# A change to a kernel

A Trainium2 kernel in Tile for eight cores. Each change is traced through the code before it is run; then its result is given, and at the end why.

## The inputs

From the reference program:

~~~python
D_MODEL = 1024
BATCH = 1
SEQ = 1024
DEPTH = 1
CHUNK = 64
N_MEM = 256
HEAD_DIM = 64
D_MIX = D_MODEL
FOX_HEADS = D_MIX // 2 // HEAD_DIM
CHK_HEADS = D_MIX // 2 // HEAD_DIM
D_FOX = FOX_HEADS * HEAD_DIM
D_CHK = CHK_HEADS * HEAD_DIM
LEFT_CHUNKS = 8
BAND = (LEFT_CHUNKS + 1) * CHUNK
MAX_REL = 128
N_REL = 2 * MAX_REL + 1
Q_BLOCK = 128
MEM_HEADS = 4
MEM_HEAD_DIM = D_MODEL // MEM_HEADS
D_FF = 4 * D_MODEL
EPS = 1e-6
D_IN = 3 * D_FOX + FOX_HEADS + 3 * D_CHK
kernel_name = 'hybrid_fox_chunkrel_memxattn_block'
_drawn_inputs = setup_float32
def setup_float32(seed: int = 0) -> dict:
    key = jax.random.key(0)
    ks = jax.random.split(key, 24)
    f32 = jnp.float32
    def w(k, shape, fan_in):
        return jax.random.normal(k, shape, f32) * fan_in ** -0.5
    def gain(k, n):
        return 1.0 + 0.05 * jax.random.normal(k, (DEPTH, n), f32)
    return {
        'x': jax.random.normal(ks[0], (BATCH, SEQ, D_MODEL), f32),
        'mem': jax.random.normal(ks[1], (BATCH, N_MEM, D_MODEL), f32),
        'w_in': w(ks[2], (DEPTH, D_MODEL, D_IN), D_MODEL),
        'b_fgt': 3.0 + 0.1 * jax.random.normal(ks[3], (DEPTH, FOX_HEADS), f32),
        'rel_bias': 0.2 * jax.random.normal(ks[4], (DEPTH, CHK_HEADS, N_REL), f32),
        'g_fox_out': gain(ks[5], D_FOX),
        'g_chk_out': gain(ks[6], D_CHK),
        'w_out': w(ks[7], (DEPTH, D_MIX, D_MODEL), D_MIX),
        'g_mix_pre': gain(ks[8], D_MODEL),
        'g_mix_post': gain(ks[9], D_MODEL),
        'g_mem_kv': gain(ks[10], D_MODEL),
        'w_mq': w(ks[11], (DEPTH, D_MODEL, D_MODEL), D_MODEL),
        'w_mk': w(ks[12], (DEPTH, D_MODEL, D_MODEL), D_MODEL),
        'w_mv': w(ks[13], (DEPTH, D_MODEL, D_MODEL), D_MODEL),
        'w_mo': w(ks[14], (DEPTH, D_MODEL, D_MODEL), D_MODEL),
        'g_mem_pre': gain(ks[15], D_MODEL),
        'g_mem_post': gain(ks[16], D_MODEL),
        'w_ff1': w(ks[17], (DEPTH, D_MODEL, D_FF), D_MODEL),
        'w_ff2': w(ks[18], (DEPTH, D_FF, D_MODEL), D_FF),
        'g_ff_pre': gain(ks[19], D_MODEL),
        'g_ff_post': gain(ks[20], D_MODEL),
    }
def setup_float32(seed=0):
    import zlib
    import numpy as np
    out = dict(_drawn_inputs(seed))
    spreads = {}
    factors = {}
    for name, (base, spread) in spreads.items():
        noise = np.random.default_rng([zlib.crc32(name.encode()), seed]).standard_normal(out[name].shape)
        drawn = base * np.exp(spread * noise) if base else spread * noise
        out[name] = __import__('jax').numpy.asarray(drawn.astype(out[name].dtype))
    for name, factor in factors.items():
        out[name] = (out[name] * factor).astype(out[name].dtype)
    return out
def setup_inputs():
    return {k: jnp.asarray(v).astype(jnp.bfloat16) for k, v in setup_float32(0).items()}
~~~

## The kernel

This version passes the check below. Lines that stand in the diff are not repeated here, as marked.

~~~python
import contextlib
import concourse.bass as bass
from concourse import mybir
from concourse.replica_groups import PhysicalAddress, get_dma_mask_from_physical, logical_to_physical_core_id
BF = mybir.dt.bfloat16
F32 = mybir.dt.float32
ACT = mybir.ActivationFunctionType
ALU = mybir.AluOpType
AX = mybir.AxisListType
EPS = 1e-6
NEG = -1e30
GROUPS = [list(range(8))]
def input_shard_spec():
    ab = ("core_a", "core_b")
    full = ("core_a", "core_b", "hbm")
    return {
        "mem": (None, "hbm", None),
        "w_mq": (None, None, ab),
        "w_mk": (None, None, ab),
        "w_mv": (None, None, ab),
        "w_mo": (None, ab, None),
        "rel_bias": (None, full, None),
        "b_fgt": (None, full),
    }
def kernel(tc, ins, outs):
    nc = tc.nc
    V, S, PE, G, SP = nc.vector, nc.scalar, nc.tensor, nc.gpsimd, nc.sync
    x = ins["x"][0]
    w_in = ins["w_in"][0].rearrange("(t p) c -> p t c", p=128)
    out = outs[0][0]
    S.preload_act_table_set("natural_log_exp_and_others")
    stack = contextlib.ExitStack()
    ET = mybir.EngineType
    with stack:
        stack.enter_context(tc.manual_schedule())
# ... lines 36 to 42 stand in the diff
            return big.tile(shape, dt, name=name, offset=off)
# ... lines 44 to 52 stand in the diff
        xs = [at(O_AB + 16 * K + 2 * K * i, [128, 1024], BF, "xt%d" % i) for i in range(8)]
        xT = at(O_AB, [128, 8, 1024], BF, "xT")
        for i in range(8):
            SP.dma_start(out=xs[i][:], in_=x[i * 128:(i + 1) * 128, :])
        gr = c([40, 128], BF, "gr")
        S.dma_start(out=gr[0:8, :], in_=ins["g_mix_pre"][0].rearrange("(t p) -> t p", p=128))
        trow = c([1, 257], BF, "trow")
        S.dma_start(out=trow[:], in_=ins["rel_bias"][0])
        pid = SP.partition_id()
        W = at(O_E, [128, 8, 386], BF, "W")
        for g in (0, 1, 2):
            SP.dma_start(out=W[:, :, g * 128:g * 128 + 64], in_=w_in[:, :, bass.ds(pid * 64 + g * 512, 64)])
            SP.dma_start(out=W[:, :, g * 128 + 64:g * 128 + 128], in_=w_in[:, :, bass.ds(pid * 64 + 1544 + g * 512, 64)])
            if g == 2:
                SP.dma_start(out=W[:, :, 384:385], in_=w_in[:, :, bass.ds(pid + 1536, 1)], allow_slow_non_contiguous=True)
        brow = c([128, 1], BF, "brow")
        SP.dma_start(out=brow[:], in_=ins["b_fgt"][0].partition_broadcast(128))
        epsc = c([128, 1], F32, "epsc")
        V.memset(epsc[:], EPS)
        ident = c([128, 128], BF, "ident")
        J = c([128, 128], BF, "J")
        Mf = c([128, 128], BF, "Mf")
        H4 = c([128, 128], BF, "H4")
        tri = c([128, 128], F32, "tri")
        ones = c([128, 128], F32, "ones")
        onec = c([128, 1], BF, "onec")
        o8 = c([128, 8], F32, "o8")
        ex = c([128, 9], F32, "ex")
        text = c([1, 400], BF, "text")
        gc = c([128, 8], F32, "gc")
        gc2 = c([128, 24], F32, "gc2")
        t256 = c([1, 1], F32, "t256")
        Hk = c([128, 256], BF, "Hk")
        ssq = c([128, 8], F32, "ssq")
        rs = c([128, 8], F32, "rs")
        dg = [c([128, 128], BF, "dg%d" % i) for i in range(6)]
        tdr = nc.dram_tensor("tdr", [1, 400], BF)
        o = O_T
        fqT = at(o, [128, 1024], BF, "fqT"); o += 2 * K
# ... lines 92 to 105 stand in the diff
        G.affine_select(out=ident[:], in_=ident[:], pattern=[[-1, 128]], compare_op=ALU.not_equal, fill=1.0, base=0, channel_multiplier=1)
        V.memset(text[:], 0.0)
        G.memset(J[:], 0.0)
        G.affine_select(out=J[:], in_=J[:], pattern=[[1, 128]], compare_op=ALU.not_equal, fill=1.0, base=-127, channel_multiplier=1)
        G.memset(Mf[:], 0.0)
        G.affine_select(out=Mf[:], in_=Mf[:], pattern=[[1, 128]], compare_op=ALU.is_ge, fill=NEG, base=-127, channel_multiplier=1)
        G.memset(H4[:], 0.0)
# ... lines 113 to 119 stand in the diff
            S.activation(out=o_, in_=o_, func=ACT.Exp, scale=-0.5)
        def sumsq(i):
            if i % 2 == 0 or i == 7:
                S.activation(out=junka[:], in_=xs[i][:], func=ACT.Square, scale=1.0 / 32, accum_out=ssq[:, i:i + 1])
            else:
                V.scalar_tensor_tensor(out=junkv[:], in0=xs[i][:], scalar=1.0 / 1024, in1=xs[i][:],
                                       op0=ALU.mult, op1=ALU.mult, accum_out=ssq[:, i:i + 1])
        def rsx(i):
            rsq(rs[:, i:i + 2], ssq[:, i:i + 2], epsc[:])
        def xpose(i):
            V.tensor_scalar(out=dg[i % 6][:], in0=ident[:], scalar1=rs[:, i:i + 1], scalar2=None, op0=ALU.mult)
            for h in range(2):
                tp = pl_()
                for d in range(4):
                    PE.matmul(tp[:, d * 128:(d + 1) * 128], lhsT=xs[i][:, (h * 4 + d) * 128:(h * 4 + d + 1) * 128], rhs=dg[i % 6][:], start=True, stop=True)
                tps[i, h] = tp
        tps = {}
        def xevac(i):
            for h in range(2):
                (S.copy if h else V.tensor_copy)(out=xT[:, h * 4:h * 4 + 4, i * 128:(i + 1) * 128], in_=tps[i, h][:].rearrange("p (t s) -> p t s", t=4))
        gps = plt()
        PE.transpose(gps[:, 0:8], gr[0:8, :], ident[0:8, 0:8])
        sumsq(0); sumsq(1)
        V.tensor_copy(t256[:], trow[0:1, 256:257])
        V.tensor_scalar(out=text[0:1, 0:257], in0=trow[:], scalar1=t256[:], scalar2=None, op0=ALU.subtract)
        V.tensor_copy(gc[:], gps[:, 0:8])
        G.dma_start(out=tdr[:, :], in_=text[:])
        rsx(0)
        sumsq(2); sumsq(3)
        xpose(0); xpose(1)
        rsx(2)
        xpose(2); xpose(3)
        sumsq(4); sumsq(5)
        xevac(0); xevac(1)
        sumsq(7)
        rsx(4)
        sumsq(6)
        xevac(2); xevac(3)
        xpose(4); xpose(5)
        rsx(6)
        xevac(4)
        xpose(6); xpose(7)
        xevac(5); xevac(6); xevac(7)
        G.dma_start(out=Hk[:], in_=bass.AP(tdr, 1, [[1, 128], [1, 256]]))
        gb = gc[:].unsqueeze(2)
        for g in range(3):
            w_ = 129 if g == 2 else 128
            G.tensor_tensor(out=W[:, :, g * 128:g * 128 + w_], in0=W[:, :, g * 128:g * 128 + w_], in1=gb.to_broadcast([128, 8, w_]), op=ALU.mult)
# ... lines 168 to 188 stand in the diff
        wmv = at(o, [128, 8, 256], BF, "wmv"); o += 4 * K
        wmq = at(o, [128, 8, 256], BF, "wmq"); o += 4 * K
        wmo = at(o, [128, 2, 1024], BF, "wmo"); o += 4 * K
        mT = at(o, [128, 8, 128], BF, "mT"); o += 2 * K
        kT = at(o, [128, 2, 128], BF, "kT"); o += 512
        vT = at(o, [128, 2, 128], BF, "vT"); o += 512
        wqT = at(o, [128, 2, 1024], BF, "wqT"); o += 4 * K
        assert o <= O_E + 32 * K
        ab = at(O_E + 32 * K, [128, 2048], BF, "ab")
        SP.dma_start(out=memt[:], in_=ins["mem"][0])
        for t_, nm in ((wmk, "w_mk"), (wmq, "w_mq"), (wmv, "w_mv"), (wmo, "w_mo")):
# ... lines 200 to 209 stand in the diff
        for nm in ("g_mix_post", "g_mem_post", "g_ff_pre", "g_ff_post"):
            t_ = c([128, 1024], BF, "b" + nm)
            SP.dma_start(out=t_[:], in_=ins[nm][0].partition_broadcast(128))
            grow[nm] = t_
        ffl = []
        ffo = [O_W1 + 8 * K * k for k in range(8)] + [O_E + 8 * K * k for k in range(4)] + [O_WO, O_WO + 8 * K, O_AB, O_AB + 8 * K]
        def ffload(k, after=None):
            t_ = at(ffo[k], [128, 4096], BF, "ff%d" % k)
            if k < 8:
                d = SP.dma_start(out=t_[:].rearrange("p (t n) -> p t n", t=8),
                                 in_=ins["w_ff1"][0].rearrange("(t p) n -> p t n", p=128)[:, :, k * 512:(k + 1) * 512])
            else:
                kk = k - 8
                d = SP.dma_start(out=t_[:].rearrange("p (a n) -> p a n", a=4),
                                 in_=ins["w_ff2"][0][kk * 512:(kk + 1) * 512, :].rearrange("(a p) n -> p a n", p=128))
            if len(ffl) >= 2:
                dep(d, ffl[-2][1], "pace")
            if after is not None:
                dep(d, after, "hold")
            ffl.append((t_, d))
        fl = c([128, 8], F32, "fl")
        def vproj(j0):
            ps = pl_()
            for k in range(2):
                j = j0 + k
                for t in range(8):
                    PE.matmul(ps[:, k * 256:k * 256 + 129], lhsT=xT[:, t, j * 128:(j + 1) * 128], rhs=W[:, t, 256:385],
# ... lines 237 to 243 stand in the diff
            for t in range(8):
                PE.matmul(ps[:], lhsT=W[:, t, g * 128:(g + 1) * 128], rhs=xT[:, t, cols], start=(t == 0), stop=(t == 7))
            if g == 0:
                V.tensor_scalar(out=cqT[0:64, cols], in0=ps[64:128, :], scalar1=0.125, scalar2=None, op0=ALU.mult)
                V.tensor_scalar(out=fqT[0:64, cols], in0=ps[0:64, :], scalar1=0.125, scalar2=None, op0=ALU.mult)
            else:
                S.copy(out=ckT[0:64, cols], in_=ps[64:128, :])
                S.copy(out=fkT[0:64, cols], in_=ps[0:64, :])
        bcol = c([128, 1], F32, "bcol")
        fb = c([128, 8], F32, "fb")
        fe = c([128, 8], F32, "fe")
        lf = c([128, 8], F32, "lf")
        nc8 = c([128, 8], F32, "nc8")
        def gate1():
            V.tensor_copy(bcol[:], brow[:])
            V.tensor_scalar(out=fb[:], in0=fl[:], scalar1=bcol[:], scalar2=None, op0=ALU.add)
            V.scalar_tensor_tensor(out=fe[:], in0=fb[:], scalar=-1.0, in1=fb[:], op0=ALU.mult, op1=ALU.max)
            S.activation(out=fe[:], in_=fe[:], func=ACT.Exp, scale=-1.0)
            S.activation(out=fe[:], in_=fe[:], func=ACT.Ln, bias=1.0)
        def gate2():
            V.scalar_tensor_tensor(out=lf[:], in0=fb[:], scalar=0.0, in1=fe[:], op0=ALU.min, op1=ALU.subtract)
            V.tensor_tensor_scan(out=ex[:, 1:9], data0=o8[:], data1=lf[:], initial=0.0, op0=ALU.mult, op1=ALU.add)
        def gate3():
            cps = pl_()
            PE.matmul(cps[:, 0:8], lhsT=tri[:], rhs=lf[:], start=True, stop=False)
            PE.matmul(cps[:, 0:8], lhsT=ones[:], rhs=ex[:, 0:8], start=False, stop=True)
            V.tensor_scalar(out=nc8[:], in0=cps[:, 0:8], scalar1=-1.0, scalar2=None, op0=ALU.mult)
            V.tensor_copy(zk[:, :, 64], nc8[:])
            V.tensor_tensor(out=nc8[:], in0=nc8[:], in1=zk[:, :, 64], op=ALU.subtract)
            V.tensor_copy(zk[:, :, 65], nc8[:])
            V.tensor_tensor(out=zk[:, :, 66], in0=nc8[:], in1=zk[:, :, 65], op=ALU.subtract)
        def gate4():
            for h in range(2):
                ps = pl_()
# ... lines 278 to 369 stand in the diff
            rsq(mss[:], mss[:], epsc[:])
            V.tensor_scalar(out=dg[0][:], in0=ident[:], scalar1=mss[:], scalar2=None, op0=ALU.mult)
        def mem1():
            gps = plt()
            PE.transpose(gps[:, 0:24], gr2[0:24, :], ident[0:24, 0:24])
            V.tensor_copy(gc2[:], gps[:, 0:24])
            for h in range(2):
                tp = pl_()
                for d in range(4):
                    dd_ = h * 4 + d
                    PE.matmul(tp[:, d * 128:(d + 1) * 128], lhsT=memt[:, dd_ * 128:(dd_ + 1) * 128], rhs=dg[0][:], start=True, stop=True)
                V.tensor_tensor(out=mT[:, h * 4:h * 4 + 4, :], in0=tp[:].rearrange("p (t s) -> p t s", t=4),
                                in1=gc2[:, h * 4:h * 4 + 4].unsqueeze(2).to_broadcast([128, 4, 128]), op=ALU.mult)
        def memkv(wt, dst):
            ps = pl_()
            for e in range(2):
                for t in range(8):
                    PE.matmul(ps[:, e * 128:(e + 1) * 128], lhsT=wt[:, t, e * 128:(e + 1) * 128], rhs=mT[:, t, :], start=(t == 0), stop=(t == 7))
            S.copy(out=dst[:].rearrange("p a b -> p (a b)"), in_=ps[:, 0:256])
        def memq(e):
            tp = plt()
            for d in range(8):
                PE.transpose(tp[:, d * 128:(d + 1) * 128], wmq[:, d, e * 128:(e + 1) * 128], ident[:])
            (S.copy if e else V.tensor_copy)(out=wqT[:, e, :], in_=tp[:])
        def memA(h):
            ps = pl_()
            for d in range(4):
                for e in range(2):
                    dd_ = h * 4 + d
                    PE.matmul(ps[:, d * 128:(d + 1) * 128], lhsT=wqT[:, e, dd_ * 128:(dd_ + 1) * 128], rhs=kT[:, e, :], start=(e == 0), stop=(e == 1))
            V.scalar_tensor_tensor(out=ab[:, h * 512:(h + 1) * 512].rearrange("p (t m) -> p t m", t=4), in0=ps[:].rearrange("p (t m) -> p t m", t=4), scalar=1.0 / 16,
                                   in1=gc2[:, 8 + h * 4:12 + h * 4].unsqueeze(2).to_broadcast([128, 4, 128]), op0=ALU.mult, op1=ALU.mult)
        def memB(hf):
            ps = pl_()
# ... lines 404 to 434 stand in the diff
                PE.matmul(ps[:, 0:w], lhsT=ident[:], rhs=src, start=True, stop=True)
# ... lines 436 to 545 stand in the diff
        def norm0(st, eps, name):
            ste = c([128, 1], F32, name + "e")
            V.tensor_tensor(out=ste[:], in0=st[:, 0:1], in1=eps, op=ALU.add)
            return ste
        def norm1(st, ste, name):
            rr = c([128, 1], F32, name)
            S.activation(out=rr[:], in_=st[:, 1:2], func=ACT.Ln, bias=ste[:])
            S.activation(out=rr[:], in_=rr[:], func=ACT.Exp, scale=-0.5)
            return rr
        def xpre(resb):
            tp = [pl_(), pl_()]
            for d in range(8):
                PE.matmul(tp[d // 4][:, (d % 4) * 128:(d % 4 + 1) * 128], lhsT=resb[:, d * 128:(d + 1) * 128], rhs=ident[:], start=(d % 4 == 0), stop=False)
            return tp
        def xposed(tp, tgt, rr, dst):
            S.activation(out=dd[:], in_=ident[:], func=ACT.Copy, scale=rr[:])
            for d in range(8):
                PE.matmul(tp[d // 4][:, (d % 4) * 128:(d % 4 + 1) * 128], lhsT=tgt[:, d * 128:(d + 1) * 128], rhs=dd[:], start=False, stop=(d % 4 == 3))
            V.tensor_copy(dst[:, 0:4, :], tp[0][:].rearrange("p (t s) -> p t s", t=4))
            S.copy(out=dst[:, 4:8, :], in_=tp[1][:].rearrange("p (t s) -> p t s", t=4))
        st1 = c([128, 2], F32, "st1")
        for hf in range(2):
            V.scalar_tensor_tensor(out=tt[:, H[hf]], in0=pf[hf][:], scalar=rf[:], in1=pc[:, H[hf]], op0=ALU.mult, op1=ALU.add)
            S.activation(out=junka[:, H[hf]], in_=tt[:, H[hf]], func=ACT.Square, scale=1.0 / 32, accum_out=st1[:, hf:hf + 1])
        tp1 = xpre(xo)
        warm(3, wo[:, 0, 0:512])
        ste = norm0(st1, epsc[:], "rr1")
        for hf in range(2):
            V.tensor_tensor(out=tg[:, H[hf]], in0=tt[:, H[hf]], in1=grow["g_mix_post"][:, H[hf]], op=ALU.mult)
        rr1 = norm1(st1, ste, "rr1")
        xposed(tp1, tg, rr1, x1T)
        m1 = c([128, 2], F32, "m1")
        for hf in range(2):
            V.scalar_tensor_tensor(out=x1[:, H[hf]], in0=tg[:, H[hf]], scalar=rr1[:], in1=xo[:, H[hf]], op0=ALU.mult, op1=ALU.add)
            S.activation(out=junka[:, H[hf]], in_=x1[:, H[hf]], func=ACT.Square, scale=1.0 / 32, accum_out=m1[:, hf:hf + 1])
# ... lines 581 to 587 stand in the diff
            pl = pl_()
            for d in range(8):
# ... lines 590 to 616 stand in the diff
        for k in range(12, 16):
            ffload(k)
        x2 = at(O_AB + 16 * K, [128, 1024], F32, "x2")
        x2T = at(O_AB + 20 * K, [128, 8, 128], BF, "x2T")
        aT = at(O_AB + 22 * K, [128, 32, 128], BF, "aT")
        tg3 = at(O_AB + 30 * K, [128, 1024], BF, "tg3")
        st2 = c([128, 2], F32, "st2")
        for hf in range(2):
            S.activation(out=junka[:, H[hf]], in_=pmo[hf][:], func=ACT.Square, scale=1.0 / 32, accum_out=st2[:, hf:hf + 1])
            V.tensor_tensor(out=tg2[:, H[hf]], in0=pmo[hf][:], in1=g2f[:, H[hf]], op=ALU.mult)
            if hf == 0:
                ste = norm0(st2, epsc[:], "rr2")
        warm(3, x1b[:, 0:512])
        rr2 = norm1(st2, ste, "rr2")
        xposed(tp2, tg2, rr2, x2T)
        for hf in range(2):
            V.scalar_tensor_tensor(out=x2[:, H[hf]], in0=pmo[hf][:], scalar=rr2[:], in1=grow["g_mem_post"][:, H[hf]], op0=ALU.mult, op1=ALU.mult)
        G.tensor_tensor(out=x2[:], in0=x2[:], in1=x1[:], op=ALU.add)
        m2 = c([128, 1], F32, "m2")
        S.activation(out=junka[:], in_=x2[:], func=ACT.Square, scale=1.0 / 32, accum_out=m2[:])
        e2 = c([128, 1], F32, "e2")
        V.tensor_scalar(out=e2[:], in0=m2[:], scalar1=EPS, scalar2=None, op0=ALU.add)
        V.tensor_tensor(out=e2[:], in0=e2[:], in1=e2[:], op=ALU.mult)
        V.tensor_scalar(out=e2[:], in0=e2[:], scalar1=EPS, scalar2=None, op0=ALU.mult)
        rls = [at(o_rl + 2 * K * k, [128, 512], F32, "rl%d" % k) for k in range(2)]
        for b in range(8):
            ps = pl_()
            for k in range(4):
                for d in range(8):
                    PE.matmul(ps[:, k * 128:(k + 1) * 128], lhsT=ffl[b][0][:, d * 512 + k * 128:d * 512 + (k + 1) * 128], rhs=x2T[:, d, :], start=(d == 0), stop=(d == 7))
            rl = rls[b % 2]
            S.activation(out=rl[:], in_=ps[:], func=ACT.Relu)
            V.tensor_tensor(out=aT[:, b * 4:(b + 1) * 4, :].rearrange("p a c -> p (a c)"), in0=rl[:], in1=ps[:], op=ALU.mult)
        py = [pl_(), pl_()]
        st3 = c([128, 2], F32, "st3")
        oall = at(O_W1, [128, 8, 1024], BF, "oall")
        G.memset(oall[:], 0.0)
        with tc.collective(replica_groups=GROUPS, shared_outs=[oall[:]], sems=2) as cc:
            order = [(f, hf) for f in range(24) for hf in range(2)] + [(f, hf) for hf in range(2) for f in range(24, 32)]
            for f, hf in order:
                PE.matmul(py[hf][:], lhsT=aT[:, f, :], rhs=ffl[8 + f // 4][0][:, (f % 4) * 1024 + hf * 512:(f % 4) * 1024 + (hf + 1) * 512],
                          start=(f == 0), stop=(f == 31))
            for hf in range(2):
                S.activation(out=junka[:, H[hf]], in_=py[hf][:], func=ACT.Square, scale=1.0 / 32, accum_out=st3[:, hf:hf + 1])
                V.tensor_tensor(out=tg3[:, H[hf]], in0=py[hf][:], in1=grow["g_ff_post"][:, H[hf]], op=ALU.mult)
                if hf == 0:
                    ste = norm0(st3, e2[:], "rr3")
            rr3 = norm1(st3, ste, "rr3")
            for hf in range(2):
                V.scalar_tensor_tensor(out=ob[:, H[hf]], in0=tg3[:, H[hf]], scalar=rr3[:], in1=x2[:, H[hf]], op0=ALU.mult, op1=ALU.add)
            for arm in tc.SwitchCoreId([ET.Pool], n=256):
                rank = arm.logical % 8
                if rank == 0:
                    cc.wait_entry_barrier(synchronizes=[oall[:]])
                    for hf in range(2):
                        cc.wait_inc(cc.sems[hf], 80, acquire=[oall[:, :, H[hf]]])
                else:
                    root = logical_to_physical_core_id(arm.logical - rank, arm.node_id_4)
                    pa_ = PhysicalAddress.from_phys(root, node_id=arm.node_id_4)
                    for hf in range(2):
                        cc.remote_dma(oall[:, rank, H[hf]], ob[:, H[hf]], remote_sem=cc.sems[hf], pid=pa_.pnc, routing_id=pa_.rid,
                                      dma_engine_mask=get_dma_mask_from_physical(arm.pa.phys, root))
        rows = out.rearrange("(r p) n -> p r n", p=128)
        SP.dma_start(out=rows[:, 0, :], in_=ob[:])
        for hf in range(2):
            SP.dma_start(out=rows[:, 1:8, H[hf]], in_=oall[:, 1:8, H[hf]])
~~~

## The check

Each version is built for the chip and then run in the instruction-level simulator with its race detector on. The run must end, and the outputs must be finite and agree with the reference within bounds. A version can fail by a data race, a semaphore race, a deadlock, NaN or inf, wrong values, a read of memory that it has not written, or a refusal by the build. The simulator fills memory that was never written with NaN and refuses most reads of bytes that still belong to an earlier tile. Tile gives a tile its slot at its first write; tiles of one tag take their slots in the order in which the code first writes them, while other ready work may be reordered; a deadlock over slots is found when the kernel is built. The race detector takes semaphore waits and drains, with what follows from them, as order. Queue order serves between TensorE's matmuls and transposes, except in the row-tile case below; on another engine it does not order a compute instruction's write after an earlier compute instruction's read, whatever the distance. It also counts as data races, when nothing orders them, two engines on one PSUM bank and 32-partition quadrant, reads included; two matmuls from different row tiles of one tiling mode into one bank and quadrant; and two Pool instructions in which different Q7 cores both read or both write the same 16 partitions, the cores being counted from each operand's start partition. A wait on an engine's compute instruction covers its earlier compute instructions. Most reads of SBUF or PSUM bytes last written under another tensor's name are refused, padding included.

## Change 1, to the kernel above

~~~diff
--- before.py
+++ after.py
@@ -36,7 +36,15 @@
         pool = lambda name, bufs=1, **kw: stack.enter_context(tc.tile_pool(name=name, bufs=bufs, **kw))
         cst = pool("cst")
         big = pool("big")
-        psl = pool("psl", bufs=8, space=bass.MemoryType.PSUM)
+        PS = {}
+        pstack = contextlib.ExitStack()
+        stack.push(pstack)
+        def psum(**kinds):
+            pstack.close()
+            PS.clear()
+            for nm, (bufs, key) in kinds.items():
+                PS[key] = (nm, pstack.enter_context(tc.tile_pool(name=nm, bufs=bufs, space=bass.MemoryType.PSUM, reuse_waits="tile")))
+        psum(pse=(8, 1))
         K = 1024
         O_AB, O_E, O_WO, O_W1, O_T = 0, 32 * K, 68 * K, 84 * K, 148 * K
         def at(off, shape, dt, name):
@@ -44,9 +52,11 @@
         def c(shape, dt, name):
             return cst.tile(shape, dt, name=name)
         def pl_():
-            return psl.tile([128, 512], F32, name="pl")
+            return PS[1][1].tile([128, 512], F32, name="pl")
         def plt():
-            return psl.tile([128, 1024], BF, name="plt", tag="pl")
+            return PS[1][1].tile([128, 1024], BF, name="plt", tag="pl")
+        def pl2():
+            return PS[2][1].tile([128, 1024], F32, name="pl2")
         def dep(a, b, why):
             tc.add_manual_dep(a.ins, b.ins.name,
                               mybir.DependencyInfo(mybir.DependencyClass.Sync, mybir.DependencyReason.DATA), reason=why)
@@ -92,14 +102,13 @@
         fkT = at(o, [128, 1024], BF, "fkT"); o += 2 * K
         cqT = at(o, [128, 1024], BF, "cqT"); o += 2 * K
         ckT = at(o, [128, 1024], BF, "ckT"); o += 2 * K
-        va = at(o, [128, 8, 4, 64], BF, "va"); o += 4 * K
+        va = at(o, [128, 8, 2, 64], BF, "va"); o += 2 * K
         zk = at(o, [128, 8, 67], BF, "zk"); o += 1152
         junkv = at(o, [128, 1024], BF, "junkv")
-        o_ys = o; o += 2 * K
-        rcs = [at(o + 2 * K * k, [128, 512], F32, "rc%d" % k) for k in range(2)]; o += 4 * K
-        pts = [at(o + K * k, [128, 512], BF, "pt%d" % k) for k in range(6)]; o += 6 * K
-        yf = at(o, [128, 12, 128], BF, "yf"); o += 3 * K
-        yc = at(o, [128, 12, 128], BF, "yc"); o += 3 * K
+        o_p = o; o += 12 * K
+        ysr = at(o, [128, 2, 8, 64], BF, "ysr"); o += 2 * K
+        yr = at(o, [128, 2, 8, 64], BF, "yr"); o += 2 * K
+        yT = at(o, [128, 2, 4, 128], BF, "yT"); o += 2 * K
         pc = at(o, [128, 1024], F32, "pc"); o += 4 * K
         junka = at(o, [128, 1024], BF, "junka"); o += 2 * K
         G.memset(ident[:], 0.0)
@@ -113,7 +122,7 @@
         G.memset(H4[64:128, 64:128], NEG)
         G.memset(tri[:], 1.0)
         G.affine_select(out=tri[:], in_=tri[:], pattern=[[1, 128]], compare_op=ALU.is_ge, fill=0.0, base=0, channel_multiplier=-1)
-        G.memset(ckT[64:65, :], -1.0)
+        G.memset(ckT[64:65, :], 0.0)
         G.memset(cqT[64:65, :], 0.0)
         def rsq(o_, i_, eps, scale=1.0):
             S.activation(out=o_, in_=i_, func=ACT.Ln, bias=eps, scale=scale)
@@ -168,21 +177,17 @@
         G.memset(Hk[0:64, 0:64], NEG)
         G.memset(o8[:], 1.0)
         G.memset(ex[:], 0.0)
-        G.memset(va[:, :, 1::2, :], 1.0)
         G.memset(ones[:], 1.0)
         G.memset(zk[:], 0.0)
         G.memset(fkT[64:96, :], 0.0)
         G.memset(fqT[64:96, :], 1.0)
-        G.memset(fqT[96:97, :], 0.0)
-        G.memset(fkT[96:97, :], -1.0)
         G.memset(onec[:], 1.0)
         g2f = c([128, 1024], BF, "g2f")
         gr2 = c([40, 128], BF, "gr2")
         for k, nm in enumerate(["g_mem_kv", "g_mem_pre"]):
             SP.dma_start(out=gr2[k * 8:(k + 1) * 8, :], in_=ins[nm][0].rearrange("(t p) -> t p", p=128))
         for m, nm in enumerate(["g_fox_out", "g_chk_out"]):
-            SP.dma_start(out=gr2[16 + 4 * m:20 + 4 * m, :].rearrange("s (a p) -> s a p", a=2),
-                         in_=ins[nm][0].rearrange("(a s p) -> s a p", a=2, s=4))
+            SP.dma_start(out=gr2[16 + 4 * m:20 + 4 * m, :], in_=ins[nm][0].rearrange("(t p) -> t p", p=128))
         o = O_E + 6400
         memt = at(o, [128, 1024], BF, "memt"); o += 2 * K
         wmk = at(o, [128, 8, 256], BF, "wmk"); o += 4 * K
@@ -200,10 +205,7 @@
             SP.dma_start(out=t_[:], in_=ins[nm][0].rearrange("(t p) c -> p t c", p=128))
         wo = at(O_WO, [128, 8, 1024], BF, "wo")
         wsrc = ins["w_out"][0]
-        for m in range(2):
-            for a in range(2):
-                SP.dma_start(out=wo[a * 64:(a + 1) * 64, m * 4:(m + 1) * 4, :],
-                                           in_=wsrc[m * 512 + a * 256:m * 512 + (a + 1) * 256, :].rearrange("(s p) n -> p s n", p=64))
+        SP.dma_start(out=wo[:], in_=wsrc.rearrange("(s p) n -> p s n", p=128))
         xo = c([128, 1024], BF, "xo")
         SP.dma_start(out=xo[:], in_=x[bass.ds(pid * 128, 128), :])
         grow = {}
@@ -237,7 +239,7 @@
                               start=(t == 0), stop=(t == 7))
             pv = ps[:].rearrange("p (k c) -> p k c", k=2)
             S.copy(out=fl[:, j0:j0 + 2], in_=pv[:, :, 128])
-            S.copy(out=va[:, j0:j0 + 2, 0::2, :], in_=pv[:, :, 0:128].rearrange("p k (a c) -> p k a c", a=2))
+            S.copy(out=va[:, j0:j0 + 2, :, :], in_=pv[:, :, 0:128].rearrange("p k (a c) -> p k a c", a=2))
         def qkproj(g, h):
             cols = slice(h * 512, (h + 1) * 512)
             ps = pl_()
@@ -278,92 +280,70 @@
                 for k in range(4):
                     PE.matmul(ps[0:67, k * 128:(k + 1) * 128], lhsT=zk[:, 4 * h + k, :], rhs=ident[:], start=True, stop=True)
                 S.copy(out=fkT[64:67, h * 512:(h + 1) * 512], in_=ps[64:67, :])
-        mxf = c([128, 8], BF, "mxf")
-        mxc = c([128, 8], BF, "mxc")
-        mx2 = c([128, 16, 2], BF, "mx2")
-        def rowmax(mx, t, base, n, qt, kt, kk, extra):
-            cuts = [(0, n)] if n <= 512 else [(0, n - 512), (n - 512, n)]
-            for i, (c0, c1) in enumerate(cuts):
-                ps = pl_()
+        psum(pss=(2, 2), pso=(4, 1))
+        ptp = [at(o_p + 2 * K * k, [128, 1024], BF, "pq%d" % k) for k in range(3)]
+        ptt = [at(o_p + 6 * K + 2 * K * k, [128, 1024], BF, "pt%d" % k) for k in range(3)]
+        nmx = {k: c([128, 8], F32, "nmx" + k) for k in "fc"}
+        den = {k: c([128, 8], F32, "den" + k) for k in "fc"}
+        cnt = {"p": 0, "t": 0}
+        live = {}
+        accs = {}
+        def lo_of(kind, t):
+            return max(0, t - 4) if kind == "c" else 0
+        def smx(kind, t):
+            lo = lo_of(kind, t)
+            n = (t + 1 - lo) * 128
+            if kind == "c":
+                qt, kt, kk = cqT, ckT, 65
+                extra = [(n - 128, Hk[:, 0:128])]
+                if t >= 1:
+                    extra.append((n - 256, Hk[:, 128:256]))
+                if t >= 4:
+                    extra.append((0, H4[:]))
+            else:
+                qt, kt, kk = fqT, fkT, 67
+                extra = [(n - 128, Mf[:])]
+            ps = pl2()
+            for c0 in range(0, n, 512):
+                c1 = min(n, c0 + 512)
                 ex_ = [e for e in extra if c0 <= e[0] < c1]
-                PE.matmul(ps[:, 0:c1 - c0], lhsT=qt[0:kk, t * 128:(t + 1) * 128], rhs=kt[0:kk, base + c0:base + c1], start=True, stop=not ex_)
+                PE.matmul(ps[:, c0:c1], lhsT=qt[0:kk, t * 128:(t + 1) * 128], rhs=kt[0:kk, lo * 128 + c0:lo * 128 + c1], start=True, stop=not ex_)
                 for q, e in enumerate(ex_):
-                    PE.matmul(ps[:, e[0] - c0:e[0] - c0 + 128], lhsT=e[1], rhs=J[:], start=False, stop=(q == len(ex_) - 1))
-                dst = mx[:, t:t + 1] if len(cuts) == 1 else mx2[:, t + (8 if mx is mxc else 0), i:i + 1]
-                V.reduce_max(out=dst, in_=ps[:, 0:c1 - c0], axis=AX.X)
-            if t == 7:
-                a = 12 if mx is mxc else 4
-                V.reduce_max(out=mx[:, 4:8], in_=mx2[:, a:a + 4, :], axis=AX.X)
-        def fmax(t):
-            n = (t + 1) * 128
-            rowmax(mxf, t, 0, n, fqT, fkT, 97, [(n - 128, Mf[:])])
-        def cmax(t):
-            lo = max(0, t - 4)
-            n = (t + 1 - lo) * 128
-            extra = [(n - 128, Hk[:, 0:128])]
-            if t >= 1:
-                extra.append((n - 256, Hk[:, 128:256]))
-            if t >= 4:
-                extra.append((0, H4[:]))
-            rowmax(mxc, t, lo * 128, n, cqT, ckT, 65, extra)
-        def mrow(mx, dst, row, g):
-            ps = pl_()
-            for k in range(4):
-                t = 4 * g + k
-                PE.matmul(ps[:, k * 128:(k + 1) * 128], lhsT=mx[:, t:t + 1].to_broadcast([128, 128]), rhs=ident[:], start=True, stop=True)
-            S.copy(out=dst[row:row + 1, g * 512:(g + 1) * 512], in_=ps[row:row + 1, :])
-        DIAG = [[(0, 0, 512, 0)], [(1, 128, 512, 0), (3, 384, 512, 384)], [(2, 256, 512, 0)]]
-        FSL = {0: DIAG, 1: [[(j, 0, 512, 0)] for j in range(4)] + [[(j + 4, a, b, p) for (j, a, b, p) in s_] for s_ in DIAG]}
-        CSL = {0: DIAG, 1: [[(3, 0, 512, 0)], [(4, 0, 512, 0)], [(2, 0, 384, 0), (0, 0, 128, 384)],
-                            [(5, 128, 512, 0), (7, 384, 512, 384)], [(1, 0, 256, 0), (6, 256, 512, 256)]]}
-        npt = [0]
-        accs = {}
-        queue = []
-        def slot(kind, g, n):
-            sl = (CSL if kind == "c" else FSL)[g]
-            q0 = g * 512
-            ps = pl_()
-            tot = 0
-            for (j, a, b, p) in sl[n]:
-                adds = []
-                for t in range(4 * g + a // 128, 4 * g + b // 128):
-                    m = None
-                    if kind == "f":
-                        if t == j:
-                            m = Mf[:]
-                    elif t == j:
-                        m = Hk[:, 0:128]
-                    elif t == j + 1:
-                        m = Hk[:, 128:256]
-                    elif t == j + 4:
-                        m = H4[:]
-                    if m is not None:
-                        adds.append((t * 128 - q0 - a + p, m))
-                kt, qt, kk = (ckT, cqT, 65) if kind == "c" else (fkT, fqT, 97)
-                PE.matmul(ps[:, p:p + b - a], lhsT=kt[0:kk, j * 128:(j + 1) * 128], rhs=qt[0:kk, q0 + a:q0 + b], start=True, stop=not adds)
-                for i, (o_, m) in enumerate(adds):
-                    PE.matmul(ps[:, o_:o_ + 128], lhsT=J[:], rhs=m, start=False, stop=(i == len(adds) - 1))
-                tot = max(tot, p + b - a)
-            pt = pts[npt[0] % 6]
-            npt[0] += 1
-            S.activation(out=pt[:, 0:tot], in_=ps[:, 0:tot], func=ACT.Exp)
-            queue.append((kind, g, n, pt))
-        def pv():
-            kind, g, n, pt = queue.pop(0)
-            sl = (CSL if kind == "c" else FSL)[g]
-            if n == 0:
+                    PE.matmul(ps[:, e[0]:e[0] + 128], lhsT=e[1], rhs=J[:], start=False, stop=(q == len(ex_) - 1))
+            V.reduce_max(out=nmx[kind][:, t:t + 1], in_=ps[:, 0:n], axis=AX.X, negate=True)
+            p = ptp[cnt["p"] % 3]
+            cnt["p"] += 1
+            S.activation(out=p[:, 0:n], in_=ps[:, 0:n], func=ACT.Exp, bias=nmx[kind][:, t:t + 1], accum_out=den[kind][:, t:t + 1])
+            live[kind, t] = p
+        def ptr(kind, t, eng=None):
+            nb = t + 1 - lo_of(kind, t)
+            p = live[kind, t]
+            pt = ptt[cnt["t"] % 3]
+            cnt["t"] += 1
+            cuts = [(0, nb)] if nb <= 5 else [(0, nb // 2), (nb // 2, nb)]
+            for i, (b0, b1) in enumerate(cuts):
+                tp = plt()
+                for b in range(b0, b1):
+                    PE.transpose(tp[:, (b - b0) * 128:(b - b0 + 1) * 128], p[:, b * 128:(b + 1) * 128], ident[:])
+                e = (S.copy if i else V.tensor_copy) if len(cuts) == 2 else (S.copy if eng == "s" else V.tensor_copy)
+                e(out=pt[:, b0 * 128:b1 * 128], in_=tp[:, 0:(b1 - b0) * 128])
+            live[kind, t] = pt
+        def ppv(kind, t, last=False):
+            lo = lo_of(kind, t)
+            nb = t + 1 - lo
+            g = t // 4
+            if (kind, g) not in accs:
                 accs[kind, g] = pl_()
             acc = accs[kind, g]
-            v0 = 2 if kind == "c" else 0
-            for i, (j, a, b, p) in enumerate(sl[n]):
-                PE.matmul(acc[:, a:b], lhsT=va[:, j, v0:v0 + 2, :].rearrange("p a c -> p (a c)"), rhs=pt[:, p:p + b - a],
-                          start=(n == 0 and i == 0), stop=(n == len(sl) - 1 and i == len(sl[n]) - 1))
-            if n == len(sl) - 1:
-                rc = rcs[g]
-                p0 = 64 if kind == "c" else 0
-                S.activation(out=rc[0:64, :], in_=acc[64:128, :], func=ACT.Ln)
-                S.activation(out=rc[0:64, :], in_=rc[0:64, :], func=ACT.Exp, scale=-1.0)
-                return V.tensor_tensor(out=ys[p0:p0 + 64, g * 512:(g + 1) * 512], in0=acc[0:64, :], in1=rc[0:64, :], op=ALU.mult)
+            a = 1 if kind == "c" else 0
+            pt = live[kind, t]
+            for b in range(nb):
+                PE.matmul(acc[:, (t % 4) * 64:(t % 4 + 1) * 64], lhsT=pt[:, b * 128:(b + 1) * 128], rhs=va[:, lo + b, a, :], start=(b == 0), stop=(b == nb - 1))
+            if last:
+                s_ = slice(4 * g, 4 * g + 4)
+                V.reciprocal(out=den[kind][:, s_], in_=den[kind][:, s_])
+                V.tensor_tensor(out=ysr[:, a, s_, :], in0=acc[:, 0:256].rearrange("p (t d) -> p t d", t=4),
+                                in1=den[kind][:, s_].unsqueeze(2).to_broadcast([128, 4, 64]), op=ALU.mult)
         def mem0():
             mss = c([128, 1], F32, "mss")
             S.activation(out=junka[:], in_=memt[:], func=ACT.Square, scale=1.0 / 32, accum_out=mss[:])
@@ -404,31 +384,28 @@
             for e in range(2):
                 PE.matmul(ps[:], lhsT=vT[:, e, :], rhs=wmo[:, e, hf * 512:(hf + 1) * 512], start=(e == 0), stop=(e == 1))
             S.copy(out=ab[:, 1024 + hf * 512:1024 + (hf + 1) * 512], in_=ps[:])
-        ys = at(o_ys, [128, 1024], BF, "ys")
         AB = at(O_AB, [128, 8, 2048], BF, "AB")
-        def wofold(r):
-            G.tensor_tensor(out=wo[:, r, :], in0=wo[:, r, :], in1=gc2[:, 16 + r:17 + r].to_broadcast([128, 1024]), op=ALU.mult)
-        def a2a(p0, dst, sem):
-            n = 0
-            for b in range(2):
-                n += cc.remote_dma_broadcast_einops(dst[b * 64:(b + 1) * 64, 4 - 4 * b:12 - 4 * b, :], ys[p0:p0 + 64, :], remote_sem=sem, rearrange="R p (S f) -> S p R f")
-            return n
-        sqf = c([128, 4, 128], BF, "sqf")
-        sqc = c([128, 4, 128], BF, "sqc")
         H = [slice(0, 512), slice(512, 1024)]
-        def sidesq(y, sq, m):
-            S.activation(out=sq[:], in_=y[:, 4:8, :], func=ACT.Square)
-            p2 = pl_()
+        def side_t(a):
+            tp = plt()
             for s_ in range(4):
-                PE.matmul(p2[:, 0:1], lhsT=sq[:, s_, :], rhs=onec[:], start=(s_ == 0), stop=(s_ == 3))
-            rr = c([128, 1], F32, "rmix%d" % m)
-            rsq(rr[:], p2[:, 0:1], epsc[:], scale=1.0 / 512)
+                PE.transpose(tp[:, s_ * 128:(s_ + 1) * 128], yr[:, a, 2 * s_:2 * s_ + 2, :].rearrange("p r d -> p (r d)"), ident[:])
+            for k in range(2):
+                V.tensor_tensor(out=yT[:, a, 2 * k:2 * k + 2, :], in0=tp[:, k * 256:(k + 1) * 256].rearrange("p (s q) -> p s q", s=2),
+                                in1=gc2[:, 16 + 4 * a + 2 * k:18 + 4 * a + 2 * k].unsqueeze(2).to_broadcast([128, 2, 128]), op=ALU.mult)
+        def side_r(a):
+            sm = c([128, 1], F32, "sm%d" % a)
+            S.activation(out=junka[:, 0:512], in_=yr[:, a, :, :].rearrange("p r d -> p (r d)"), func=ACT.Square, accum_out=sm[:])
+            rr = c([128, 1], F32, "rmix%d" % a)
+            rsq(rr[:], sm[:], epsc[:], scale=1.0 / 512)
             return rr
-        def side(y, m, hf):
-            po = pl_()
-            for s_ in range(4):
-                last = PE.matmul(po[:], lhsT=y[:, 4 + s_, :], rhs=wo[:, m * 4 + s_, H[hf]], start=(s_ == 0), stop=(s_ == 3))
-            return po, last
+        def side_m(a):
+            po = [pl_(), pl_()]
+            for k in range(2):
+                for hf in range(2):
+                    for s_ in (2 * k, 2 * k + 1):
+                        first = PE.matmul(po[hf][:], lhsT=yT[:, a, s_, :], rhs=wo[:, a * 4 + s_, H[hf]], start=(s_ == 0), stop=(s_ == 3))
+            return po, first
         def warm(n, src, w=512):
             ps = pl_()
             for _ in range(n):
@@ -436,110 +413,96 @@
         qkproj(0, 0)
         qkproj(1, 0)
         qkproj(0, 1)
-        cmax(0); cmax(1)
+        smx("c", 3)
         qkproj(1, 1)
-        cmax(2); cmax(3)
+        smx("c", 2)
         mem0()
         vproj(0)
         vproj(2)
-        mrow(mxc, cqT, 64, 0)
+        ptr("c", 3)
+        smx("c", 1)
         vproj(4)
-        slot("c", 0, 0)
-        cmax(4)
         vproj(6)
-        slot("c", 0, 1)
+        ptr("c", 2, "s")
+        smx("c", 0)
+        ppv("c", 3)
+        gate1()
         mem1()
-        gate1()
-        cmax(5)
-        slot("c", 0, 2)
-        pv()
+        smx("c", 4)
+        ptr("c", 1)
+        ppv("c", 2)
+        gate2()
         memkv(wmk, kT)
-        pv()
-        gate2()
-        cmax(6)
+        smx("c", 5)
+        ptr("c", 0, "s")
+        ppv("c", 1)
+        gate3()
         memq(0)
-        pv()
-        gate3()
-        cmax(7)
+        smx("c", 6)
+        ptr("c", 4)
+        ppv("c", 0, last=True)
         memq(1)
         memkv(wmv, vT)
-        mrow(mxc, cqT, 64, 1)
+        gate4()
+        smx("c", 7)
+        ptr("c", 5, "s")
+        ppv("c", 4)
         memA(0); memA(1)
-        gate4()
         memB(0); memB(1)
         coll = contextlib.ExitStack()
-        cc = coll.enter_context(tc.collective(replica_groups=GROUPS, shared_outs=[AB[:], yf[:], yc[:]], sems=3))
+        cc = coll.enter_context(tc.collective(replica_groups=GROUPS, shared_outs=[AB[:], yr[:]], sems=3))
         nAB = cc.remote_dma_broadcast_einops(AB[:], ab[:], remote_sem=cc.sems[0], repeat="R p f -> S p R f")
-        slot("c", 1, 0)
-        fmax(0); fmax(1)
-        slot("c", 1, 1)
-        pv()
-        fmax(2)
-        slot("c", 1, 2)
-        pv()
-        fmax(3)
-        slot("c", 1, 3)
-        pv()
-        fmax(4)
-        mrow(mxf, fqT, 96, 0)
-        slot("c", 1, 4)
+        def a2a(a, sem):
+            return cc.remote_dma_broadcast_einops(yr[:, a, :, :], ysr[:, a, :, :].rearrange("p t d -> p (t d)"), remote_sem=sem, rearrange="R p (S f) -> S p R f")
+        smx("f", 7)
+        ptr("c", 6)
+        ppv("c", 5)
+        smx("f", 6)
+        ptr("c", 7, "s")
+        ppv("c", 6)
+        smx("f", 5)
+        ptr("f", 7)
+        ppv("c", 7, last=True)
+        nC = a2a(1, cc.sems[1])
         ffload(0)
-        pv()
-        fmax(5)
-        pv()
-        for r in (4, 5, 6, 7):
-            wofold(r)
-        nC = a2a(64, yc, cc.sems[1])
-        for r in range(4):
-            wofold(r)
         G.tensor_tensor(out=g2f[:], in0=grow["g_mem_post"][:], in1=grow["g_ff_pre"][:], op=ALU.mult)
-        slot("f", 0, 0)
-        fmax(6)
-        slot("f", 0, 1)
-        pv()
-        fmax(7)
-        slot("f", 0, 2)
-        pv()
-        mrow(mxf, fqT, 96, 1)
-        pv()
+        for t in (4, 3, 2, 1, 0):
+            smx("f", t)
+            ptr("f", t + 2)
+            ppv("f", t + 3, last=(t == 1))
         cc.wait_inc(cc.sems[0], nAB, acquire=[AB[:]])
-        cc.wait_inc(cc.sems[1], nC, acquire=[yc[:]])
-        slot("f", 1, 0)
-        slot("f", 1, 1)
-        slot("f", 1, 2)
-        for n in range(3, 7):
-            pv()
-            slot("f", 1, n)
-        pv()
-        rc_ = sidesq(yc, sqc, 1)
-        pcs = [side(yc, 1, hf)[0] for hf in range(2)]
-        pv()
+        cc.wait_inc(cc.sems[1], nC, acquire=[yr[:, 1, :, :]])
+        ptr("f", 1)
+        ppv("f", 2)
+        ptr("f", 0)
+        ppv("f", 1)
+        ppv("f", 0, last=True)
+        nF = a2a(0, cc.sems[2])
+        cc.wait_inc(cc.sems[2], nF, acquire=[yr[:, 0, :, :]])
+        side_t(1)
+        rc_ = side_r(1)
+        pcs, _ = side_m(1)
         V.tensor_scalar(out=pc[:, H[0]], in0=pcs[0][:], scalar1=rc_[:], scalar2=None, op0=ALU.mult)
-        fin = pv()
         S.activation(out=pc[:, H[1]], in_=pcs[1][:], func=ACT.Copy, scale=rc_[:])
-        nF = a2a(0, yf, cc.sems[2])
-        cc.wait_inc(cc.sems[2], nF, acquire=[yf[:]])
         coll.close()
+        psum(psl=(8, 1))
         o = O_T
         x1 = at(o, [128, 1024], F32, "x1"); o += 4 * K
         tt = at(o, [128, 1024], F32, "tt"); o += 4 * K
         tg = at(o, [128, 1024], BF, "tg"); o += 2 * K
         x1b = at(o, [128, 1024], BF, "x1b"); o += 2 * K
-        o = O_T + 12 * K + 1152 + 2 * K
+        o = o_p
         o_rl = o
         pm = at(o, [128, 1024], BF, "pm"); o += 2 * K
         pmT = at(o, [128, 8, 128], BF, "pmT"); o += 2 * K
         tg2 = at(o, [128, 1024], BF, "tg2"); o += 2 * K
         x1T = at(o, [128, 8, 128], BF, "x1T"); o += 2 * K
         ob = at(o, [128, 1024], BF, "ob"); o += 2 * K
-        warm(5, wo[:, 0, 0:512])
-        rf = sidesq(yf, sqf, 0)
-        pf = []
-        for hf in range(2):
-            p_, fop = side(yf, 0, hf)
-            pf.append(p_)
-            if hf == 0:
-                fops = [fop]
+        warm(3, wo[:, 0, 0:512])
+        side_t(0)
+        rf = side_r(0)
+        pf, fop = side_m(0)
+        fops = [fop]
         for k in range(1, 12):
             ffload(k, after=fops[0] if k == 1 else None)
         dd = c([128, 128], BF, "dd")
@@ -581,7 +544,7 @@
         r1 = norm1(m1, norm0(m1, epsc[:], "r1"), "r1")
         G.tensor_tensor(out=x1b[:], in0=x1[:], in1=grow["g_ff_pre"][:], op=ALU.mult)
         mx = c([128, 4], F32, "mx")
-        den = c([128, 4], F32, "den")
+        mden = c([128, 4], F32, "mden")
         dh = [c([128, 128], BF, "dh%d" % h) for h in range(4)]
         pmo = []
         def mlog(h):
@@ -590,27 +553,35 @@
                 PE.matmul(pl[:, 0:256], lhsT=x1T[:, d, :], rhs=AB[:, h * 2:(h + 1) * 2, d * 128:(d + 1) * 128], start=(d == 0), stop=(d == 7))
             V.reduce_max(out=mx[:, h:h + 1], in_=pl[:, 0:256], axis=AX.X)
             V.tensor_scalar(out=mx[:, h:h + 1], in0=mx[:, h:h + 1], scalar1=r1[:], scalar2=-1.0, op0=ALU.mult, op1=ALU.mult)
-            S.activation(out=pm[:, h * 256:(h + 1) * 256], in_=pl[:, 0:256], func=ACT.Exp, scale=r1[:], bias=mx[:, h:h + 1], accum_out=den[:, h:h + 1])
+            S.activation(out=pm[:, h * 256:(h + 1) * 256], in_=pl[:, 0:256], func=ACT.Exp, scale=r1[:], bias=mx[:, h:h + 1], accum_out=mden[:, h:h + 1])
         def mlog2(h):
-            V.reciprocal(out=den[:, h:h + 1], in_=den[:, h:h + 1])
-            V.tensor_scalar(out=dh[h][:], in0=ident[:], scalar1=den[:, h:h + 1], scalar2=None, op0=ALU.mult)
-        def mpv(h):
+            V.reciprocal(out=mden[:, h:h + 1], in_=mden[:, h:h + 1])
+            V.tensor_scalar(out=dh[h][:], in0=ident[:], scalar1=mden[:, h:h + 1], scalar2=None, op0=ALU.mult)
+        def mtr(h):
             tp = pl_()
             for r in range(2):
                 PE.matmul(tp[:, r * 128:(r + 1) * 128], lhsT=pm[:, (2 * h + r) * 128:(2 * h + r + 1) * 128], rhs=dh[h][:], start=True, stop=True)
             S.copy(out=pmT[:, 2 * h:2 * h + 2, :], in_=tp[:, 0:256].rearrange("p (t s) -> p t s", t=2))
+        def mpv(h):
             if not pmo:
                 pmo.extend([pl_(), pl_()])
             for hf in range(2):
                 for r in (2 * h, 2 * h + 1):
                     PE.matmul(pmo[hf][:], lhsT=pmT[:, r, :], rhs=AB[:, r, 1024 + hf * 512:1024 + (hf + 1) * 512], start=(r == 0), stop=(r == 7))
-        for h in range(4):
-            mlog(h)
-            if h:
-                mlog2(h - 1)
+        mlog(0)
+        mlog(1)
+        mlog2(0)
+        mlog(2)
+        mlog2(1)
+        mlog(3)
+        mtr(0)
+        mlog2(2)
+        mtr(1)
         mpv(0)
         mlog2(3)
+        mtr(2)
         mpv(1)
+        mtr(3)
         mpv(2)
         tp2 = xpre(x1b)
         mpv(3)
~~~

### Trace

1. The diff, in order.
- PSUM pools: `psl` (8 banks) becomes `psum(...)`, which closes the old pools and opens new ones, with `pl2` [128,1024] F32 of two banks.
- SBUF map at O_T: `va` shrinks to [128,8,2,64] (2K). `o_ys`, `rcs`, `pts`, `yf`, `yc` go. `o_p` with 12K, `ysr`, `yr`, `yT` come.
- Constants: `ckT[64:65]` is 0.0; the ones in `va` and row 96 of `fqT`/`fkT` go.
- Loads: `gr2` gains and `wo` use plain 128-row order.
- `vproj` writes the new `va`.
- Attention: `rowmax`, `mrow`, `slot`, `pv` become `smx`, `ptr`, `ppv`.
- `side`, `sidesq`, `wofold`, `a2a` become `side_t`, `side_r`, `side_m` and a new `a2a`.
- The schedule is rewritten; `coll.close()` is followed by `psum(psl=(8, 1))`.
- Late tiles: `o = o_p` replaces `o = O_T + 12 * K + 1152 + 2 * K`.
- Memory attention: `mden`, `mtr` split out of `mpv`, and a new order.

2. PSUM space. `psum(pss=(2, 2), pso=(4, 1))`: one `pl2` is 4096 bytes a partition, so two banks; two of them take 4 banks, and `pso` takes 4. The total is 8 of 8. `pl` and `plt` share the tag `pl`, 2 KiB each. This fits.

3. Slots of `pso`. Could held accumulators exhaust four slots? `accs["c",0]` lives from `ppv("c", 3)` to `ppv("c", 0, last=True)`; `accs["c",1]` starts at `ppv("c", 4)`, after that. The loop `for t in (4, 3, 2, 1, 0)` calls `ppv("f", 7..3)`, with `last` at t=1, which is tile 4; group 0 opens at tile 3. One accumulator is live at a time, `ptr` adds at most two tiles, and `side_m` holds two. No cycle arises here.

4. Accumulation in `ppv`. Each t owns 64 columns of one bank, with `start=(b == 0)`. The Trainium skill's PSUM page says that a first matmul clears the written bits over the bank but not the data. Each t finishes all its b before the next t starts, so finished columns keep their values. In `smx` each 512-column chunk is one bank: for c, t=5, n=640, chunk [0,512) takes H4 at 0 and `Hk[:, 128:256]` at 384, and chunk [512,640) takes `Hk[:, 0:128]` at 512. Each group stays inside its bank and is complete before the next.

5. Rotation of `ptp`. Writes go c3→0, c2→1, c1→2, c0→0, c4→1, c5→2, c6→0, c7→1, f7→2, f6→0. c0 reuses 0 after `ptr("c", 3)`; c4 reuses 1 after `ptr("c", 2, "s")`; c5 follows `ptr("c", 1)`; f4 reuses 2 after `ptr("f", 7)`. For `ptt`: c0 reuses 0 after `ppv("c", 3)`, c4 reuses 1 after `ppv("c", 2)`, f7 reuses 2 after `ppv("c", 5)`. At the end f0 comes after f3's `ppv`. No buffer is overwritten before its read.

6. Values. The row maximum is now a bias, `bias=nmx[...]`, and `den` is the accumulator output of the same Exp, so removing the ones in `va` loses nothing. Row 64 of `cqT` and `ckT` is zero, adding nothing; `kk` is 67 for f, and `gate4` writes `fkT[64:67]` before `smx("f", 7)`. The columns 256:320 of `W` are fox and 320:384 chunk, which agrees with `a = 1 if kind == "c" else 0`.

7. Exchange and mix. `ysr[:, a, s_, :]` holds query rows on partitions; `(S f)` splits 512 columns into 8 tiles of 64, one per destination core, which owns rows `pid * 128`. The receiver has `yr[:, a, R, :]`. The transpose of two R blocks gives feature r*64+d on partitions, matching `(s p)` of `wo` and `(t p)` of `gr2`. The two exchanges use `cc.sems[1]` and `cc.sems[2]`, each with its own wait. No mismatch.

8. SBUF map, in bytes from O_T. fqT, fkT, cqT, ckT end at 8192. `va` now ends at 10240 (before, 12288). `zk` takes 1152, so `o_p` is 11392. ptp and ptt run to 23680, ysr to 25728, yr to 27776, yT to 29824, pc to 33920, junka to 35968. The total shrinks by 2 KiB, so space is no problem. `junkv` shares `o_p`, but its uses in `sumsq` precede the first `smx`.

9. Late tiles. From `o = O_T`: x1 0..4096, tt 4096..8192, tg 8192..10240, x1b 10240..12288. Then `o = o_p`: `pm = at(o, [128, 1024], BF, "pm")` at 11392..13440. Does `pm` overlap `x1b`? Yes, in 11392..12288, 896 bytes, elements 576 to 1023 of `x1b`. The old start was 12288+1152+2048 = 15488, clear of it; the shrink of `va` moved `o_p` below the end of `x1b`.

10. Are their lives disjoint? `G.tensor_tensor(out=x1b[:], ...)` writes all of `x1b` before `mlog(0)`. `mlog(0)` then writes `pm[:, 0:256]`, bytes 11392..11904, inside `x1b`. The reader of `x1b` comes afterwards: `tp2 = xpre(x1b)` stands after `mpv(2)`, and its d=4 takes elements 512..639, which contain 576 onward. So `x1b` is still live at the first write of `pm`.

11. What follows? `pm` gets its place at its first write and needs the release of the overlapping `x1b`. That release needs `xpre(x1b)` and `warm(3, x1b[:, 0:512])`. Those stand on the TensorE queue after `mtr(0)` and `mpv(0)`, which need `pm` and `pmT`. With `tc.manual_schedule()` in force, the written order holds: `pm` waits for a reader that comes behind `pm`'s own consumers. That is a closed cycle over a slot, which the build finds. If overlap by offset were instead tracked only as accesses, `xpre` would read bytes last written as `pm`, and the simulator would refuse the read.

12. Other late overlaps. tg at 8192..10240 ends before `o_p`. pmT, tg2, x1T and ob start at 13440 or later, over `ptp`/`ptt`, whose last reads are in `ptr("f", 0)` and `ppv("f", 0, last=True)`. `rls` reuse pm and pmT after `mtr(3)` and `mpv(3)`; rl0 also covers the tail of `x1b`, read for the last time earlier. ysr, yr and yT lie above ob, which ends at 21632. Only the pair `pm`/`x1b` clashes.

13. Weighing. One fault is certain on every schedule: `pm` laid over live `x1b`. The likeliest first sign is a slot deadlock at the build; next is a refused read in `xpre(x1b)`. The attention rewrite itself closes. The forecast is a failure by deadlock.

Verdict before the run: it deadlocks (chance of passing: 4 in 100).

### Result

The version deadlocked.

~~~text
concourse.bass_interp.DeadlockException: Deadlock detected!
Tile pm_966 (needed by I-1085, InstActivation from kernel.py::556) is waiting for a slot of tag 'offset=162944 bytes=2048 bufs=1 align_bytes=32' of pool 'big' (bufs=1); live tiles on the bytes of that tag's free slots: x1b_965.
Tile ff14_1178 (needed by I-1179, InstDMACopy from kernel.py::225) is waiting for a slot of tag 'offset=0 bytes=8192 bufs=1 align_bytes=32' of pool 'big' (bufs=1); live tiles on the bytes of that tag's free slots: AB_388.
If tiles on the same bytes must be live at the same time, give one of them other bytes, for example with offset= or a larger ring window.
Core 0, ins I-1097, InstActivation from kernel.py::556 deadlocked waiting for instruction I-1085, InstActivation from kernel.py::556 to start in instruction I-1097
Core 0, ins I-1098, InstReciprocal from kernel.py::558 deadlocked waiting for instruction I-1085, InstActivation from kernel.py::556 to complete in instruction I-1098
Core 0, ins I-1099, InstTensorScalarPtr from kernel.py::559 deadlocked waiting for instruction I-1098, InstReciprocal from kernel.py::558 to complete in instruction I-1099
Core 0, ins I-1109, InstTensorReduce from kernel.py::554 deadlocked waiting for instruction I-1099, InstTensorScalarPtr from kernel.py::559 to start in instruction I-1109
Core 0, ins I-1110, InstTensorScalarPtr from kernel.py::555 deadlocked waiting for instruction I-1109, InstTensorReduce from kernel.py::554 to complete in instruction I-1110
Core 0, ins I-1111, InstActivation from kernel.py::556 deadlocked waiting for instruction I-1109, InstTensorReduce from kernel.py::554 to complete in instruction I-1111
Core 0, ins I-1111, InstActivation from kernel.py::556 deadlocked waiting for instruction I-1110, InstTensorScalarPtr from kernel.py::555 to complete in instruction I-1111
[cut]
~~~

## Trying a fix

Steps 9 to 11 found it. `pm_966` at offset 162944 is `O_T` (151552) plus 11392, and waits on `x1b_965`, whose bytes end at `O_T` plus 12288. `o = o_p` set it off; the late tiles must start where `x1b` ends. `ff14_1178` waits on `AB_388` as a consequence.

~~~diff
--- before.py
+++ after.py
@@ -492,5 +492,5 @@
         tg = at(o, [128, 1024], BF, "tg"); o += 2 * K
         x1b = at(o, [128, 1024], BF, "x1b"); o += 2 * K
-        o = o_p
+        o = O_T + 12 * K
         o_rl = o
         pm = at(o, [128, 1024], BF, "pm"); o += 2 * K
~~~

`pm` now takes 12288 to 14336 from `O_T`, and `ob` ends at 22528, below `ysr` at 23680. `rls` still cover only `pm` and `pmT`, and the `ptp` and `ptt` tiles underneath are finished. `ff14` can follow once `mpv(3)` frees `AB`. The main risk is a fault that the deadlock hid in the pool switches, the exchange or the new attention, since the values have not yet run; the space and slot counts hold. Chance of passing: 77 in 100.

The patched version passed the check.

The run confirms that moving the late tiles closes the deadlock, that `ff14_1178` was stuck as a consequence, and that no second fault lay behind it; the patched version was not run on a chip. The patch cures the fault and gives up no part of the change. "must start where `x1b` ends" is too strict: from `O_T`, `x1b` ends at 12288, and the kernel before the change started them at 15488. No other printed place needs mending.

## Why change 1 failed

Tiles placed by offset that overlap are first written in program order, and each waits for the last use of the tiles written earlier on its bytes. Such a wait never ends when that last use stands behind work that needs the new tile, as `xpre(x1b)` and the later `warm(3, x1b[:, 0:512])` stand behind `mtr` and `mpv`. The rule is settled for Tile, and the message reports such a wait. Before the change, the late start was written out as `O_T + 12 * K + 1152 + 2 * K`, clear of `x1b`; `o = o_p` makes it depend on the tiles before `o_p`, and the smaller `va` puts that offset below the end of `x1b`.

On a chip. The build stops while the instructions are being ordered, so no program exists and nothing reaches a chip.

On a chip. The build stops while the instructions are being ordered, so no program exists and nothing reaches a chip.

The trace in hindsight. The forecast was right, and steps 9 to 11 decided it. Step 11 left open a refused read in `xpre(x1b)` as the alternative; it did not arise, because an overlap by offset is ordered by a wait for the release of the earlier tile.

The pass of the patched version settles for the check what steps 2 to 7 argued about slots, accumulation, rotation, values and the exchange. Nothing in the attention rewrite had to change.

To carry over. When a change resizes a tile or moves a start offset in a hand-laid SBUF map, add up again every later tile that reuses those offsets. For two tiles sharing bytes, check that the last use of the one written first does not stand behind work that needs the other.
